# A change to a kernel

A Trainium2 kernel in raw Bass. Each change is traced through the code before it is run; then its result is given, and at the end why.

## The inputs

From the reference program:

~~~python
D_MODEL = 2048
BATCH = 1
SEQ = 256
DEPTH = 1
CHUNK = 64
N_MEM = 256
NORM_EPS = 1e-6
NEG_INF = -1e30
A_HEADS = 8
A_HEAD_DIM = 128
A_WIDTH = A_HEADS * A_HEAD_DIM
A_LEFT_CHUNKS = 8
A_BAND = (A_LEFT_CHUNKS + 1) * CHUNK
REL_CLIP = 128
B_HEADS = 16
B_HEAD_DIM = 64
B_WIDTH = B_HEADS * B_HEAD_DIM
DECAY_LORA = 64
ICLR_LORA = 64
GN_EPS = 64e-5
C_HEADS = 4
C_HEAD_DIM = 256
C_WIDTH = C_HEADS * C_HEAD_DIM
IN_SPLITS = (A_WIDTH,) * 4 + (B_WIDTH,) * 4 + (DECAY_LORA, ICLR_LORA) + (C_WIDTH,) * 2 + (D_MODEL,) * 3
IN_COLS = sum(IN_SPLITS)
BRANCH_WIDTH = D_MODEL // 2
N_BRANCH = 3
ATTN_HEAD_DIM = 128
ATTN_HEADS = BRANCH_WIDTH // ATTN_HEAD_DIM
ATTN_WIDTH = ATTN_HEADS * ATTN_HEAD_DIM
MOBA_BLOCK = 256
MOBA_TOPK = 3
QUERY_CHUNK = 64
GLA_HEADS = 4
GLA_VAL_DIM = BRANCH_WIDTH // GLA_HEADS
GLA_KEY_DIM = GLA_VAL_DIM // 2
GLA_KEY_WIDTH = GLA_HEADS * GLA_KEY_DIM
GLA_VAL_WIDTH = GLA_HEADS * GLA_VAL_DIM
GLA_GATE_RANK = 16
GLA_GATE_TAU = 16.0
GLA_CHUNK = 64
def setup_inputs(seed=0):
    out = dict(first_inputs(seed))
    for name, value in second_inputs(seed + 1).items():
        if name != "x":
            out[name + "_2"] = value
    return out
def setup_inputs(seed=0):
    import zlib
    import numpy as np
    out = dict(_drawn_inputs(seed))
    spreads = {}
    factors = {'a_q_g': 8.0,
     'a_k_g': 7.344,
     'b_mu_w': 29.662,
     'b_k_k': 62.408,
     'b_ln_b': 6.51,
     'mem_norm_g': 8.0,
     'c_q_g': 8.0,
     'c_k_g': 8.0,
     'gla_b_2': 8.0,
     'gla_norm_w_2': 23.996,
     'norm2_w_2': 4.585,
     'final_norm_w_2': 8.481,
     'a_rel_bias': 3.554,
     'b_k_a': 3.817}
    for name, (base, spread) in spreads.items():
        noise = np.random.default_rng([zlib.crc32(name.encode()), seed]).standard_normal(out[name].shape)
        drawn = base * np.exp(spread * noise) if base else spread * noise
        out[name] = jnp.asarray(drawn.astype(out[name].dtype))
    for name, factor in factors.items():
        out[name] = (out[name] * factor).astype(out[name].dtype)
    return out
~~~

## The kernel

This version passes the check below. Parts that the changes do not touch are left out, as marked.

~~~python
from collections import Counter, namedtuple
from contextlib import ExitStack
import numpy as np
import concourse.bass as bass
from concourse import mybir
ALU = mybir.AluOpType
ACT = mybir.ActivationFunctionType
F32 = mybir.dt.float32
F32R = mybir.dt.float32r
U8 = mybir.dt.uint8
AX = mybir.AxisListType.X
P = 128
T = 256
D = 2048
KD = D // P
BW = 1024
KB = BW // P
CHUNK = 64
NC = T // CHUNK
# ... lines 20 to 25 left out
EPS = 1e-6
GN_EPS = 64e-5
# ... lines 28 to 34 left out
KINDS = {"wide": (2, 4), "rows": (2, 4), "pair": (2, 4), "trio": (2, 3), "narrow": (4, 1)}
DMAS = {"wide": 1, "rows": 1, "pair": 2, "trio": 2, "narrow": 1}
def plan_stream():
# ... lines 38 to 41 left out
    def values(body, *at):
        return [b._replace(kind="rows") if j in at else b for j, b in enumerate(body)]
    def wide(w, col, n, operand, evac, kt=KD, kind="wide"):
        return [Block(w, kt, kind, col + 512 * j, operand, evac, j) for j in range(n)]
    def rows(w, col, n, operand, evac, kt=KD):
        return wide(w, col, n, operand, evac, kt, "rows")
    def gated(w, gate_col, up, evac):
        return [b for j in range(4) for b in (
            Block(w, KD, "rows", gate_col + 512 * j, "h", "gate", j),
            Block(up, KB, "rows", 512 * j, "y", evac, j))]
    phase("lora", [Block("w_in", KD, "narrow", LORA_COL, "h", "lora", 0)])
    for p in range(-1, KB):
        if p + 1 < KB:
            phase(f"B{p + 1}", [Block("w_in", KD, "pair", B_COL + P * (p + 1), "h", "rwkv", p + 1)])
        if p >= 0:
            phase(f"A{p}", [Block("w_in", KD, "rows" if p in (4, 5) else "wide", A_COL + 512 * p, "h", "a_cols", p)])
# ... lines 58 to 63 left out
    phase("gate_c", rows("w_in", GC_COL, 4, "h", "gate_c"))
    phase("up_c", rows("w_up_c", 0, 4, "y", "merge_c", KB))
    phase("o", rows("w_o", 0, 4, "h", "residual"))
# ... lines 67 to 73 left out
    phase("gate_3", rows("w_in_2", M_COL + 4096, 4, "h", "gate_3"))
    phase("up_3", rows("w_br_conv_2", 0, 4, "y", "merge_3", KB))
    phase("o2", rows("w_out_2", 0, 4, "h", "residual"))
    phase("ffn", [b for i in range(NF) for b in (
        Block("w_ffn_gate_2", KD, "rows", 512 * i, "h", "ffn_gate", i),
        Block("w_ffn_up_2", KD, "rows", 512 * i, "h", "ffn_up", i))])
    phase("ffn_down", rows("w_ffn_down_2", 0, 4, "f", "residual", KF))
    units, first = [], []
    for m, b in enumerate(blocks):
        first.append(len(units))
        units.extend((m, u) for u in range(b.kt // KINDS[b.kind][0]))
    return blocks, phases, units, first
ROWS1 = [("mem_norm_g", 16)]
ROWS2 = [("b_mu_rkv", 24), ("b_w0", 8), ("b_a0", 8), ("b_k_k", 8), ("b_k_a", 8), ("b_r_k", 8), ("b_ln_w", 8),
         ("b_ln_b", 8), ("a_q_g", 1), ("a_k_g", 1), ("c_q_g", 2), ("c_k_g", 2), ("gla_b_2", 4), ("gla_norm_w_2", 2),
         ("conv_w_2", 24), ("b_mu_w", 1)]
N_ROW_DMAS = len(ROWS1) + len(ROWS2) + 1
HEAD0 = {"a": 0, "c": 8, "q": 12}
TURN_AT = 1
STEPS = ([("prod", 2)] + [(f"{s}{l}", q) for l in range(1, LEVELS) for s, q in (("g", 2), ("x", 3))]
         + [(f"{s}{c}", q) for c in range(NC) for s, q in (("w", 1), ("u", 2), ("s", 2 if c < NC - 1 else 0))]
         + [("o", 2), ("mean", 3), ("kk", 2), ("var", 10)])
FIRST_STEPS = [("o", 5), ("kk", 6), ("var", 5)]
def plan_fill():
    upto, n = {}, 0
    for p in range(-1, KB):
        for step, quarters in FIRST_STEPS if p < 0 else STEPS:
            n += quarters
            upto[p, step] = n
    return upto
CROSS = {"norm_g": 0, "merged": 4, "norm1_w_2": 8, "merged_2": 12, "norm2_w_2": 16, "ffn": 20}
def build(nc, dram, out):
    blocks, phases, units, first = plan_stream()
    n_units = len(units)
    landed = []
    for n, (m, _) in enumerate(units):
        landed.append((landed[n - RING] if n >= RING else 0) + 16 * DMAS[blocks[m].kind])
    def last_unit(m):
        return first[m + 1] - 1 if m + 1 < len(first) else n_units - 1
    with ExitStack() as ctx:
        sem_of = {}
        def sem(name):
            if name not in sem_of:
                sem_of[name] = ctx.enter_context(nc.semaphore(name))
            return sem_of[name]
# ... lines 119 to 128 left out
        ident = sb("ident", [P, P])
        ones = sb("ones", [P, P])
        blk = sb("blk", [P, P])
# ... lines 132 to 142 left out
        small = sb("small", [P, 32])
# ... lines 144 to 158 left out
        def area(kb, *shape):
            at, size = int(kb * 256), int(np.prod(shape))
            assert at + size <= ARENA, (kb, shape)
            v = arena[:, at:at + size]
# ... lines 163 to 165 left out
        v1, v2, at = {}, {}, 0
        for name, rows in ROWS1:
            v1[name], at = at, at + rows
        n_rows1, at = at, 0
        for name, rows in ROWS2:
            v2[name], at = at, at + rows
        n_rows2 = at
# ... lines 173 to 176 left out
        gp = ctx.enter_context(nc.psum_tensor("gp", [P, 2, UNIT], F32))
        ps = ctx.enter_context(nc.psum_tensor("ps", [P, 4, 512], F32))
        psA, psB, psC, psD = (ps[:, b, :] for b in range(4))
        psCD = ps[:, 2:4, :].rearrange("p a b -> p (a b)")
        cross = [ps[:, 2 * e:2 * e + 2, :].rearrange("p a b -> p (a b)") for e in range(2)]
        rows1, rows2 = area(16, P), area(16.5, P)
        n_x, n_junk = [area(64, 2, 512), area(68, 2, 512)], area(72, 2, 512)
        g_x = [area(56 + 4 * j, 2, 512) for j in range(4)]
        a_q, a_k, a_v, a_z = area(0, KB, T), area(8, KB, T), area(16, 2, BW), area(24, KB, T)
        r_raw = [area(32, 4, T + 1), area(36.25, 4, T + 1)]
        lora, lora_x = area(40.5, T + 1), area(41.75, T)
        r_d, r_rkv, w2a2 = area(42.75, 3, T), area(45.75, 3, T), area(48.75, 2, BW)
        r_sg, r_aa, r_kk, r_sq, r_rs = (area(56.75 + j, T) for j in range(5))
        r_bo = area(40.5, T)
        r_cs, r_cm0, r_e1, r_e2 = (area(61.75 + 1.125 * j, NC, CHUNK + 1) for j in range(4))
        r_ar, r_bt, r_kt, r_rk = area(66.25, NC, 2 * CHUNK), area(68.25, T), area(69.25, T), area(70.25, T)
        r_cm, r_x, r_xt, r_g = (area(71.25 + j, NC, CHUNK) for j in range(4))
        r_akr, r_arb = area(75.25, NC, 2 * CHUNK), area(77.25, NC, CHUNK)
        r_vt, r_btt, r_ktt = (area(78.25 + j, NC, CHUNK) for j in range(3))
# ... lines 196 to 202 stand in the diff
        a_bias, a_hankel = [area(64, 2, T), area(66, 2, T)], [area(68, T), area(69, T)]
        ext = area(70, 384)[0:8, :]
        hn_sq, hn_rs = area(64, UNIT), area(68, UNIT)
        c_q, c_z = area(72, KB, T), area(56, KB, T)
        sig_c, sig_3 = area(0, 4 * UNIT), area(56, 4 * UNIT)
        mem_rows = [area(16, D), area(64, D)]
        mem_t = [area(24, UNIT), area(28, UNIT)]
        c_k, c_v = area(24, KB, T), area(64, 2, BW)
        c_sq, c_rs = area(48, UNIT), area(52, UNIT)
        c_bias = area(80, 2, T)
        q_qk = area(0, 2 * 2 * UNIT)
        q_q, q_k, q_v = area(0, KB, T), area(8, KB, T), area(16, 2, BW)
        q_bias, q_dist = [area(32, 2, T), area(34, 2, T)], area(36, 2, T)
        l_q, l_k, l_z = area(24, 4, T), area(28, 4, T), area(72, KB, T)
        l_down, l_up, l_v = area(80, T), area(81, 512), area(56, 2, BW)
        v_raw = [area(0, 3, T), area(3, 3, T)]
        v_cu, v_y, v_t = area(6, T + 2), area(8, KB, T), area(16, T)
        l_kv, l_e1, l_e2, l_qin, l_kin = area(17, T), area(20, T), area(21, T), area(22, T), area(23, T)
        l_exp, l_log, l_cs = area(68, 4 * T), area(48, 4 * T), area(52, 4 * T)
# ... lines 222 to 229 left out
        def level_mask(v, l):
            return v[:].rearrange("p (b w) -> p b w", w=1 << l).unsqueeze(1).to_broadcast([P, NC, CHUNK // (2 << l), 1 << l])
        def each(v, n, w):
            return v.unsqueeze(1).to_broadcast([P, n, w])
        block = ctx.enter_context(nc.Block())
        class Seen:
            def __init__(self, eng):
                self.eng, self.n = eng, Counter()
            def need(self, name, k=1):
                self.n[name] += k
                self.eng.wait_ge(sem(name), self.n[name])
# ... lines 241 to 252 left out
            def fill(k=1):
                for _ in range(k):
                    if todo:
                        unit(todo.pop(0))
# ... lines 257 to 261 left out
            def fill(p, step):
                while todo and todo[0] - first_todo < upto[p, step] // 4:
                    unit(todo.pop(0))
# ... lines 265 to 276 left out
        def source(b, u):
# ... lines 278 to 282 left out
            if b.kind in ("wide", "rows"):
# ... lines 284 to 287 left out
        def _(sp):
# ... lines 289 to 309 left out
            for name, rows in ROWS1:
                src = dram[name]
                src = src.rearrange("l (r c) -> (l r) c", c=P) if len(src.shape) == 2 else src.rearrange("(r c) -> r c", c=P)
                sp.dma_start(rows1[v1[name]:v1[name] + rows, :], src).then_inc(sem("rows_landed"), 16)
            n_dma = len(ROWS1)
            for name, rows in ROWS2:
                at = v2[name]
                if name == "b_mu_w":
                    sp.dma_start(rows2[at:at + 1, 0:64], dram["b_mu_w"]).then_inc(sem("rows_landed"), 16)
                    sp.dma_start(rows2[at:at + 1, 64:128], dram["b_mu_a"]).then_inc(sem("rows_landed"), 16)
# ... lines 320 to 325 left out
                sp.dma_start(rows2[at:at + rows, :], src).then_inc(sem("rows_landed"), 16)
# ... lines 327 to 344 left out
        def _(pool):
            seen = Seen(pool)
            def link(ins):
                ins.then_inc(sem("pool_step"), 1)
                seen.need("pool_step")
            pool.memset(ident[:], 0.0)
            link(pool.memset(small[:], 0.0))
            link(pool.memset(small[:, 24:25], EPS))
            link(pool.memset(small[:, 25:26], GN_EPS))
            pool.affine_select(out=ident[:], in_=ident[:], compare_op=ALU.not_equal, fill=1.0, base=0,
                               pattern=[[-1, P]], channel_multiplier=1).then_inc(sem("ident_ready"), 1)
            pool.memset(ones[:], 1.0)
            link(pool.memset(blk[:], 0.0))
            link(pool.memset(blk[0:64, 0:64], 1.0))
            pool.memset(blk[64:128, 64:128], 1.0).then_inc(sem("ones_ready"), 1)
# ... lines 360 to 366 left out
            def mask(dst, *selects, fold=True):
# ... lines 368 to 370 left out
                for k, (view, op, base, pattern, mult) in enumerate(selects):
# ... lines 372 to 389 left out
            link(pool.tensor_tensor(eye[:], ident[:, 0:CHUNK], ident[:, CHUNK:P], ALU.add))
# ... lines 391 to 447 left out
        def _(act):
            seen = Seen(act)
            def root(dst, src, eps=EPS):
                at = {EPS: 24, GN_EPS: 25, 0.0: 26}[eps]
                act.activation(dst, src, ACT.Sqrt, bias=small[:, at:at + 1]).then_inc(sem("root_ready"), 1)
# ... lines 453 to 531 left out
            def cross_high(dst):
                seen.need("cross_turned")
                act.activation(dst, cross[(seen.n["cross_turned"] - 1) % 2], ACT.Copy).then_inc(sem("cross_hi"), 1)
            def row_sums(j, sq, ready):
# ... lines 536 to 539 left out
                for a in range(2):
                    ins = act.activation(sq[:, a, :], xr[:, a, 512 * j:512 * j + 512], ACT.Square, scale=D ** -0.5,
                                         accum_out=stat[:, 4 * a + j:4 * a + j + 1])
                ins.then_inc(sem("row_sums"), 1)
            def row_root():
                seen.need("row_mean")
                root(stat[:, 8:10], stat[:, 8:10])
# ... lines 547 to 555 left out
            def up_and_project(up, project, sq, next_high=False):
                m0, m1 = phases[up][0], phases[project][0]
                for m in range(m0, m1 + 4):
# ... lines 559 to 564 left out
                    if m >= m1:
                        row_sums(m - m1, sq, lambda j: wait_evacuated(act, m1 + j))
# ... lines 567 to 569 left out
            def heads_norm(src, size, buf, rs, fill, fills, ready=lambda half: None):
                for half in range(2):
# ... lines 572 to 581 left out
                    root(rs[:, 0:w], psCD[:, 0:w])
                    fill(fills)
            def attention(which, n_heads, dt, fill, fills):
                h0 = HEAD0[which]
                for h in range(n_heads + 1):
                    if h < n_heads:
# ... lines 588 to 590 left out
                        for tt in range(2):
                            k = 2 * (g % 2) + tt
                            ins = act.activation(s[:, tt, :], s[:, tt, :], ACT.Exp, bias=small[:, k:k + 1],
                                                 accum_out=small[:, 4 + k:5 + k])
                        ins.then_inc(sem("exp_done"), 1)
                    if h:
                        split_y(g0=h - 1, dt=dt)
                    fill(fills)
            def split_y(g0, dt):
                seen.need("y_t")
                act.activation(y_hi[:, g0 * dt:g0 * dt + dt, :].rearrange("p a b -> p (a b)"), att_t[:, 0:dt * T],
                               ACT.Copy).then_inc(sem("y_hi"), 1)
            def pair_begin(p):
                fill(p - 1, "o")
                act.wait_ge(sem("lora_z"), p + 1)
                act.activation(r_sg, psA[:, 0:T], ACT.Sigmoid, bias=g2("b_w0", p))
                act.activation(r_aa, psA[:, T:2 * T], ACT.Sigmoid, bias=g2("b_a0", p)).then_inc(sem("sigmoids"), 1)
                act.wait_ge(sem("kk_ready"), p + 1)
                act.activation(r_sq, r_kk, ACT.Square).then_inc(sem("kk_sq"), 1)
                if p:
# ... lines 611 to 617 stand in the diff
                act.activation(r_e1[:, :, :], r_cm0[:, :, :], ACT.Exp, scale=-KAPPA)
                act.activation(r_e2[:, :, :], r_cm0[:, :, :], ACT.Exp, scale=KAPPA).then_inc(sem("decays"), 1)
                fill(p - 1, "var")
            def deviation(p):
                act.wait_ge(sem("dev_ready"), p + 1)
# ... lines 623 to 629 stand in the diff
            def pair(p):
                fill(p, "prod")
                for l in range(1, LEVELS):
                    act.wait_ge(sem("g_done"), p * (LEVELS - 1) + l)
                    act.activation(one_of_pair(r_g, l, 1), packed(psB, l), ACT.Copy).then_inc(sem("g_read"), 1)
                    if l == 1 and p:
                        pair_end(p - 1)
                    fill(p, f"g{l}")
                for c in range(NC):
                    fill(p, f"w{c}")
                act.wait_ge(sem("o_done"), p + 1)
                act.activation(r_o, psB[:, 0:T], ACT.Copy).then_inc(sem("o_read"), 1)
            act.wait_ge(sem("ident_ready"), 1)
            act.activation(small[:, 27:28], small[:, 26:27], ACT.Sqrt)
            for j in range(4):
                row_sums(j, n_junk, lambda j: act.wait_ge(sem(f"x_landed{j}"), 16))
            hi(0)
            row_root()
            hi(1)
# ... lines 649 to 662 left out
            variance(KB - 1)
# ... lines 664 to 674 left out
            for a in range(2):
                act.wait_ge(sem(f"mem_landed{a}"), 16)
                for q in range(2):
                    if a:
                        act.wait_ge(sem("mem_sums"), q + 1)
                    act.activation(mem_t[q], mem_rows[a][:, q * UNIT:(q + 1) * UNIT], ACT.Square, scale=D ** -0.5,
                                   accum_out=small[:, 20 + 2 * a + q:21 + 2 * a + q]).then_inc(sem("mem_sums"), 1)
                fill(1)
            act.wait_ge(sem("mem_mean"), 1)
            root(small[:, 28:30], small[:, 28:30])
# ... lines 685 to 710 left out
            seen.need("act_step")
            act.activation(l_exp, l_exp, ACT.Exp, scale=-1.0).then_inc(sem("act_step"), 1)
            seen.need("act_step")
            act.activation(l_exp, l_exp, ACT.Ln, bias=1.0).then_inc(sem("gla_ln"), 1)
            fill(4)
            def decays(h):
# ... lines 717 to 720 left out
            decays(0)
            for h in range(4):
                fill(5)
                act.wait_ge(sem("gla_o"), h + 1)
                act.activation(l_sq[:, :, :].rearrange("p a b -> p (a b)"), psC, ACT.Square, scale=1.0 / 16).then_inc(sem("gla_sq"), 1)
                fill(5)
                act.wait_ge(sem("gla_ss"), h + 1)
                root(l_rs, psD[:, 0:T])
                fill(2)
                seen.need("gla_y")
                act.activation(y_hi[:, 2 * h:2 * h + 2, :].rearrange("p a b -> p (a b)"), l_y, ACT.Copy).then_inc(sem("y_hi"), 1)
                if h < 3:
                    decays(h + 1)
# ... lines 734 to 760 left out
        def _(dve):
            seen = Seen(dve)
            def link(ins):
                ins.then_inc(sem("dve_step"), 1)
                seen.need("dve_step")
            def inverse_root(dst, least=None):
                seen.need("root_ready")
                if least is not None:
                    link(dve.tensor_scalar(dst, dst, least, None, ALU.max))
                link(dve.reciprocal(dst, dst))
# ... lines 771 to 823 left out
            def cross_low(dst, rounded):
                seen.need("cross_hi")
                dve.tensor_tensor(dst, cross[(seen.n["cross_hi"] - 1) % 2], rounded.bitcast(F32), ALU.subtract).then_inc(sem("cross_lo"), 1)
            dve_n = Counter()
            def row_scales():
                seen.need("row_sums", 4)
                dve.tensor_reduce(stat[:, 8:10], stat[:, 0:8].rearrange("p (a b) -> p a b", b=4), AX, ALU.add).then_inc(sem("row_mean"), 1)
            def norm(fill, k, lead=0):
# ... lines 832 to 839 left out
                inverse_root(stat[:, 8:10])
                seen.need("gain_landed", 16)
# ... lines 842 to 854 left out
            def up_and_project(up, project, next_rows=False):
                m0, m1 = phases[up][0], phases[project][0]
                for m in range(m0, m1 + 4):
# ... lines 858 to 864 left out
                    if next_rows and m >= m1:
                        j = m - m1
                        if j == 0:
                            seen.need("gain_landed", 16)
                        wait_evacuated(dve, m)
                        cols = gain[:, 512 * j:512 * j + 512].unsqueeze(1).to_broadcast([P, 2, 512])
                        dve.tensor_tensor(g_x[j], piece(xr, j), cols, ALU.mult).then_inc(sem("norm_rows"), 1)
            def heads_norm(dst, gain, per_head, rs, fill, fills):
                for half in range(2):
                    seen.need("root_ready")
                    for hd in range(4 // per_head):
                        r = rs[:, hd * T:(hd + 1) * T]
                        link(dve.reciprocal(r, r))
# ... lines 878 to 884 left out
            def attention(which, n_heads, dt, biases, z, fill, fills):
                h0 = HEAD0[which]
                scale = (dt * P) ** -0.5
                def scores(h):
# ... lines 889 to 899 left out
                    link(dve.tensor_reduce(small[:, 8 + k:10 + k], s[:, :, :], AX, ALU.max))
                    dve.tensor_scalar(small[:, k:k + 2], small[:, 8 + k:10 + k], -1.0, None, ALU.mult).then_inc(sem("max_ready"), 1)
                scores(0)
                for h in range(n_heads):
# ... lines 904 to 908 left out
                    link(dve.reciprocal(small[:, 4 + k:6 + k], small[:, 4 + k:6 + k]))
                    for tt in range(2):
                        ins = dve.tensor_scalar(s[:, tt, :], s[:, tt, :], small[:, 4 + k + tt:5 + k + tt], None, ALU.mult)
# ... lines 912 to 920 left out
                    if z is None:
                        dve.tensor_copy(att_t[:, 0:dt * T], psB[:, 0:dt * T]).then_inc(sem("y_t"), 1)
                    else:
                        dve.tensor_tensor(att_t[:, 0:dt * T], psB[:, 0:dt * T], zz, ALU.mult).then_inc(sem("y_t"), 1)
                    low_y(y_hi[:, h * dt:h * dt + dt, :], y_lo[:, h * dt:h * dt + dt, :], att_t[:, 0:dt * T])
            def low_y(h, l, src):
                seen.need("y_hi")
# ... lines 928 to 931 left out
            def pair_begin(p):
                raw = r_raw[p % 2]
                wait_evacuated(dve, phases[f"B{p}"][0])
                for q in (1, 0, 2):
                    ins = dve.scalar_tensor_tensor(r_rkv[:, q, :], raw[:, q, 0:T], g2("b_mu_rkv", 8 * q + p),
                                                   r_d[:, q, :], ALU.mult, ALU.add)
                ins.then_inc(sem("shift_done"), 1)
                dve.wait_ge(sem("shift_done"), p + 1)
                r, k, v = (r_rkv[:, q, :] for q in range(3))
                dve.tensor_scalar(r_kk, k, g2("b_k_k", p), None, ALU.mult).then_inc(sem("kk_ready"), 1)
                if p:
                    deviation(p - 1)
                dve.wait_ge(sem("sigmoids"), p + 1)
                for c in range(NC):
                    ins = dve.tensor_tensor_scan(r_cs[:, c, 1:CHUNK + 1], ones[:, 0:CHUNK], r_sg[:, c * CHUNK:(c + 1) * CHUNK],
                                                 0.0, ALU.mult, ALU.add)
                link(ins)
                dve.tensor_tensor(r_cm0[:, :, :], r_cs[:, :, :],
                                  r_cs[:, :, CHUNK // 2:CHUNK // 2 + 1].to_broadcast([P, NC, CHUNK + 1]), ALU.subtract)\
                    .then_inc(sem("mid_ready"), 1)
                link(dve.tensor_scalar(r_af, r_aa, g2("b_k_a", p), one_minus_ka[:, p:p + 1], ALU.mult, ALU.add))
# ... lines 953 to 960 stand in the diff
                dve.tensor_tensor(r_ar[:, :, CHUNK:2 * CHUNK], two(r), r_e1[:, :, 1:CHUNK + 1], ALU.mult)
                dve.tensor_tensor(two(r_bt), two(r_aa), r_e2[:, :, 1:CHUNK + 1], ALU.mult).then_inc(sem("ab_ready"), 1)
                dve.tensor_tensor(two(r_kt), two(r_o2), r_e2[:, :, 1:CHUNK + 1], ALU.mult)
                dve.tensor_tensor(small[:, 16:19], r_e1[:, 0:3, CHUNK], r_e2[:, 1:4, 0], ALU.mult).then_inc(sem("kr_ready"), 1)
                dve.wait_ge(sem("kr_ready"), p + 1)
                fill(p - 1, "var")
            def deviation(p):
# ... lines 968 to 976 stand in the diff
            def pair(p):
                if p == 0:
                    dve.wait_ge(sem("masks_ready"), 1)
                dve.wait_ge(sem("inverse_reset"), p + 1)
                dve.wait_ge(sem("prod_b"), p + 1)
                both = lambda v: v.rearrange("p (a b) -> p a b", b=2 * CHUNK)
                dve.copy_predicated(one_of_pair(r_xt, 0, 1), level_mask(m_level_t[0], 0), one_of_pair(both(psA)[:, :, 0:CHUNK], 0, 1))
                dve.wait_ge(sem("prod_ab"), p + 1)
                dve.copy_predicated(r_cm[:, :, :], each(m_strict[:], NC, CHUNK), two(psD[:, 0:T])).then_inc(sem("ab_read"), 1)
                dve.copy_predicated(one_of_pair(r_x, 0, 0), level_mask(m_level[0], 0), one_of_pair(two(psD[:, 0:T]), 0, 0))
                dve.copy_predicated(r_arb[:, :, :], each(m_upper[:, CHUNK:2 * CHUNK], NC, CHUNK), both(psA)[:, :, CHUNK:2 * CHUNK])
                dve.wait_ge(sem("prod_k"), p + 1)
                dve.copy_predicated(r_akr[:, :, :], each(m_upper[:], NC, 2 * CHUNK), both(psC)).then_inc(sem("k_read"), 1)
                if p:
                    pair_end(p - 1)
                for l in range(1, LEVELS):
                    n = p * (LEVELS - 1) + l
                    if l == 2 and p:
                        low_y(y_hi[:, p - 1, :], y_lo[:, p - 1, :], r_t)
                    dve.wait_ge(sem("xg_done"), n)
                    ins = dve.copy_predicated(one_of_pair(r_xt, l, 1), level_mask(m_level_t[l], l), packed(psC, l))
                    if l < LEVELS - 1:
                        ins = dve.copy_predicated(one_of_pair(r_x, l, 0), level_mask(m_level[l], l), packed(psD, l))
                    ins.then_inc(sem("x_ready"), 1)
                    if l == 2:
# ... lines 1002 to 1004 left out
                        dve.tensor_copy(r_vt[:, :, :], two(psA[:, 0:T]))
                        dve.tensor_copy(r_btt[:, 0:3, :], two(psA[:, T:T + 3 * CHUNK])).then_inc(sem("vb_copied"), 1)
                    if l == 3:
                        dve.wait_ge(sem("k_turned"), p + 1)
                        dve.tensor_copy(r_ktt[:, 0:3, :], two(psA[:, 0:3 * CHUNK])).then_inc(sem("k_copied"), 1)
                    fill(p, f"x{l}")
                for c in range(NC):
# ... lines 1012 to 1014 left out
                    dve.tensor_copy(r_u[:, c, :], psC[:, 0:CHUNK]).then_inc(sem("u_read"), 1)
                    if c < NC - 1:
                        scale = small[:, 16 + c:17 + c]
                        dve.wait_ge(sem("s_done"), 3 * p + c + 1)
                        if c == 0:
                            ins = dve.tensor_scalar(r_s[:, 0, :], psD[:, 0:CHUNK], scale, None, ALU.mult)
                        else:
                            ins = dve.scalar_tensor_tensor(r_s[:, c, :], psD[:, 0:CHUNK], scale, r_sf[:, c - 1, :], ALU.mult, ALU.add)
                        ins.then_inc(sem("s_read"), 1)
                        if c < NC - 2:
                            dve.wait_ge(sem("s_read"), 3 * p + c + 1)
                            link(dve.tensor_scalar(r_sf[:, c, :], r_s[:, c, :], small[:, 17 + c:18 + c], None, ALU.mult))
                        fill(p, f"s{c}")
                dve.wait_ge(sem("bonus_done"), p + 1)
                dve.tensor_tensor(r_bo, psD[:, 0:T], r_rkv[:, 2, :], ALU.mult).then_inc(sem("bonus_read"), 1)
                dve.wait_ge(sem("bonus_read"), p + 1)
            fill = filler(unit, ["lora", "B0"])
            norm(fill, 1, LEAD)
            fill(2)
            dve.wait_ge(sem("vec_turned"), 1)
            dve.tensor_copy(vec1[:, 0:n_rows1], psA[:, 0:n_rows1])
            link(dve.tensor_copy(vec2[:, 0:n_rows2], psA[:, P:P + n_rows2]))
            dve.tensor_scalar(one_minus_mu[:], vec2[:, v2["b_mu_rkv"]:v2["b_mu_rkv"] + 24], -1.0, 1.0, ALU.mult, ALU.add)
            dve.tensor_scalar(one_minus_ka[:], vec2[:, v2["b_k_a"]:v2["b_k_a"] + 8], -1.0, 1.0, ALU.mult, ALU.add)\
                .then_inc(sem("vec_ready"), 1)
            dve.wait_ge(sem("vec_ready"), 1)
            wait_evacuated(dve, 0)
            dve.wait_ge(sem("zeros_ready"), 1)
            link(dve.tensor_tensor(lora_x, lora[:, 0:T], lora[:, 1:T + 1], ALU.subtract))
            dve.scalar_tensor_tensor(lora_x, lora_x, g2("b_mu_w"), lora[:, 1:T + 1], ALU.mult, ALU.add).then_inc(sem("lora_shifted"), 1)
            fill.drain()
            fill = planned(unit)
            pair_begin(0)
            for p in range(KB):
                pair(p)
# ... lines 1050 to 1055 stand in the diff
            fill = filler(unit, ["gate_b"])
            heads_norm(a_q, "a_q_g", 1, hn_rs, fill, 5)
            heads_norm(a_k, "a_k_g", 1, hn_rs, fill, 5)
            fill.drain()
            fill = filler(unit, ["C"])
            wait_evacuated(dve, phases["C"][0] - 1)
            attention("a", 8, 1, a_bias, a_z, fill, 4)
            fill.drain()
            fill = filler(unit, ["gate_a"])
            fill(10)
            dve.wait_ge(sem("mem_sums"), 4)
            sums = small[:, 20:24].rearrange("p (a b) -> p a b", b=2)
            dve.tensor_tensor(small[:, 28:30], sums[:, :, 0], sums[:, :, 1], ALU.add).then_inc(sem("mem_mean"), 1)
            inverse_root(small[:, 28:30])
            for a in range(2):
                dve.tensor_scalar(mem_rows[a], mem_rows[a], small[:, 28 + a:29 + a], None, ALU.mult).then_inc(sem("mem_scaled"), 1)
                fill(1)
            fill.drain()
            def mem_low(q):
                seen.need("mem_hi")
# ... lines 1076 to 1078 left out
            for q in range(4):
                if q >= 2:
                    dve.wait_ge(sem("mem_lo"), q - 1)
                for g in range(2):
                    seen.need("turned")
                    src = ps[:, (seen.n["turned"] - 1) % 2, :]
# ... lines 1085 to 1120 left out
            for h in range(4):
# ... lines 1122 to 1128 left out
                dve.copy_predicated(l_at[:, :, :], each(m_gla[:], 2, P), psB[:, 0:T].rearrange("p (a b) -> p a b", b=P))
                dve.tensor_copy(l_kt[:, :, :].rearrange("p a b -> p (a b)"), psB[:, T:2 * T]).then_inc(sem("gla_a_read"), 1)
                for c in range(3):
                    dve.wait_ge(sem("gla_kv"), 3 * h + c + 1)
                    src = psA[:, T:2 * T] if c % 2 == 0 else psD[:, T:2 * T]
# ... lines 1134 to 1140 left out
                inverse_root(l_rs)
                for e in range(2):
                    ins = dve.scalar_tensor_tensor(l_y[:, e * T:(e + 1) * T], psC[:, e * T:(e + 1) * T],
# ... lines 1144 to 1156 left out
            def scale_piece(j):
                seen.need("row_sums")
# ... lines 1159 to 1162 left out
            for m in range(m0, m1 + 4):
                for n in block_units(m):
# ... lines 1165 to 1167 left out
                    if n == first[m0] + 1:
                        seen.need("root_ready")
                        dve.reciprocal(stat[:, 8:10], stat[:, 8:10]).then_inc(sem("scale_ready"), 1)
# ... lines 1171 to 1175 left out
                if m == m1 + 1:
                    seen.need("gain_landed", 16)
                if m > m1:
                    scale_piece(m - m1 - 1)
            seen.need("row_sums")
            dve.tensor_reduce(stat[:, 8:10], stat[:, 0:8].rearrange("p (a b) -> p a b", b=4), AX, ALU.add).then_inc(sem("row_mean"), 1)
            seen.need("root_ready")
            dve.reciprocal(stat[:, 8:10], stat[:, 8:10]).then_inc(sem("root_final"), 1)
            seen.need("root_final")
# ... lines 1185 to 1190 left out
        def _(pe):
            seen = Seen(pe)
# ... lines 1193 to 1196 left out
            def unit(n, part=None):
# ... lines 1198 to 1209 left out
                across = 2 if b.kind == "rows" else tiles
# ... lines 1211 to 1214 left out
                for j in sorted({j for j, _ in steps}):
                    k = u * k_tiles + j
                    if b.kind == "rows":
# ... lines 1218 to 1225 left out
                    for c in [c for i, c in steps if i == j]:
                        o = gp[:, s, c * T:(c + 1) * T]
                        at = (j * tiles + c) * P
                        wh, wl = w_hi[:, slot, at:at + P], w_lo[:, slot, at:at + P]
# ... lines 1230 to 1238 left out
                def fill(p, step):
                    while todo and total - len(todo) < upto[p, step]:
                        n, part = todo.pop(0)
                        unit(n, part=part)
# ... lines 1243 to 1262 left out
            def turn_rows(e, src):
                if e >= 2:
                    pe.wait_ge(sem("cross_lo"), e - 1)
                for c in range(4):
                    for a in range(2):
                        ins = pe.transpose(cross[e % 2][:, c * T + a * P:c * T + (a + 1) * P], src[:, a, c * P:(c + 1) * P], ident[:])
# ... lines 1269 to 1294 left out
            def turn(batches):
                for tiles in batches:
                    if pe_n["turn"] >= 2:
                        pe.wait_ge(sem("turn_copied"), pe_n["turn"] - 1)
                    bank = ps[:, pe_n["turn"] % 2, :]
                    for j, src in enumerate(tiles):
                        ins = pe.transpose(bank[:, j * P:(j + 1) * P], src, ident[:])
# ... lines 1302 to 1304 left out
            def heads_norm(per_head, buf, fill, fills):
                for _ in range(2):
                    seen.need("hn_sq")
# ... lines 1308 to 1316 left out
            def attention(which, n_heads, dt, q, k, v, fill, fills):
                h0 = HEAD0[which]
                def scores(h):
# ... lines 1320 to 1322 left out
                    for tt in range(2):
                        for d in range(dt):
                            ins = pe.matmul(ps[:, 2 + g % 2, tt * T:(tt + 1) * T], q[:, h * dt + d, tt * P:(tt + 1) * P],
# ... lines 1326 to 1328 left out
                for h in range(n_heads):
# ... lines 1330 to 1336 left out
                    for tt in range(2):
                        for kt in range(2):
                            ins = pe.transpose(psA[:, kt * T + tt * P:kt * T + (tt + 1) * P],
                                               att_s[g % 2][:, tt, kt * P:(kt + 1) * P], ident[:])
                    ins.then_inc(sem("p_turned"), 1)
                    fill(fills - fills // 2)
                    pe.wait_ge(sem("pt_copied"), g + 1)
                    if h:
                        pe.wait_ge(sem("y_t"), HEAD0[which] + h)
                    for d in range(dt):
                        for kt in range(2):
                            at = (h * dt + d) * P
                            ins = pe.matmul(psB[:, d * T:(d + 1) * T], v[:, kt, at:at + P], att_pt[:, kt, :],
                                            start=(kt == 0), stop=(kt == 1))
                    ins.then_inc(sem("pv_done"), 1)
            heads = [slice(0, 64), slice(64, 128)]
            chunk = lambda c: slice(c * CHUNK, (c + 1) * CHUNK)
            def on_heads(out, *terms):
                for i, (left, right) in enumerate(terms):
# ... lines 1356 to 1361 stand in the diff
                pe.matmul(psA[:, T:2 * T], w2a2[:, 1, cols], lora_x[:, :], start=True, stop=True).then_inc(sem("lora_z"), 1)
                fill(p - 1, "o")
                if p:
# ... lines 1365 to 1381 stand in the diff
                    ins = on_heads(psA[:, 2 * c * CHUNK:2 * (c + 1) * CHUNK], (r_bt[:, chunk(c)], r_ar[:, c, :]))
                ins.then_inc(sem("prod_b"), 1)
                for c in range(NC):
                    ins = on_heads(psD[:, chunk(c)], (r_ar[:, c, 0:CHUNK], r_bt[:, chunk(c)]))
                ins.then_inc(sem("prod_ab"), 1)
                pe.wait_ge(sem("kr_ready"), p + 1)
                for c in range(NC):
                    ins = on_heads(psC[:, 2 * c * CHUNK:2 * (c + 1) * CHUNK], (r_kt[:, chunk(c)], r_ar[:, c, :]))
                ins.then_inc(sem("prod_k"), 1)
                fill(p, "prod")
                for l in range(1, LEVELS):
                    n = p * (LEVELS - 1) + l
                    if l == 1:
                        pe.wait_ge(sem("ab_read"), p + 1)
                    else:
                        pe.wait_ge(sem("x_ready"), n - 1)
                    for t in range(NC):
                        ins = on_heads(packed(psB, l)[:, t], (r_cm[:, t, :], one_of_pair(r_xt, l, 1)[:, t]))
                    ins.then_inc(sem("g_done"), 1)
# ... lines 1401 to 1416 left out
                    for t in range(NC):
                        ins = on_heads(packed(psC, l)[:, t], (r_x[:, t, :], one_of_pair(r_g, l, 1)[:, t]))
                    if l < LEVELS - 1:
                        for t in range(NC):
                            ins = on_heads(packed(psD, l)[:, t], (r_g[:, t, :], one_of_pair(r_x, l, 0)[:, t]))
# ... lines 1422 to 1424 left out
                for c in range(NC):
                    at, rt = r_ar[:, c, 0:CHUNK], r_ar[:, c, CHUNK:2 * CHUNK]
                    ak, rk = r_akr[:, c, 0:CHUNK], r_akr[:, c, CHUNK:2 * CHUNK]
                    state = []
                    if c:
                        pe.wait_ge(sem("s_read"), 3 * p + c)
                        state = [(at, r_s[:, c - 1, :])]
                    on_heads(psA[:, 0:CHUNK], (ak, r_vt[:, c, :]), *state).then_inc(sem("w_done"), 1)
# ... lines 1433 to 1436 left out
                    on_heads(psC[:, 0:CHUNK], (r_xt[:, c, :], r_w[:, c, :])).then_inc(sem("u_done"), 1)
                    fill(p, f"u{c}")
                    pe.wait_ge(sem("u_read"), NC * p + c + 1)
                    if c < NC - 1:
                        on_heads(psD[:, 0:CHUNK], (r_btt[:, c, :], r_u[:, c, :]), (r_ktt[:, c, :], r_vt[:, c, :]))\
                            .then_inc(sem("s_done"), 1)
                    else:
                        pe.matmul(psD[:, 0:T], blk[:], r_rk, start=True, stop=True).then_inc(sem("bonus_done"), 1)
                    if c:
                        state = [(r_s[:, c - 1, :], rt)]
                    ins = on_heads(psB[:, chunk(c)], (r_vt[:, c, :], rk), (r_u[:, c, :], r_arb[:, c, :]), *state)
                    fill(p, f"s{c}")
                ins.then_inc(sem("o_done"), 1)
            pe.wait_ge(sem("ident_ready"), 1)
            fill = filler(unit, ["lora", "B0"])
            norm("norm_g", fill, 1)
            fill(2)
            pe.wait_ge(sem("rows_landed"), 16 * N_ROW_DMAS)
            pe.transpose(psA[:, 0:n_rows1], rows1[0:n_rows1, :], ident[0:n_rows1, 0:n_rows1])
            pe.transpose(psA[:, P:P + n_rows2], rows2[0:n_rows2, :], ident[0:n_rows2, 0:n_rows2]).then_inc(sem("vec_turned"), 1)
            pe.wait_ge(sem("ones_ready"), 1)
            fill.drain()
            pe.wait_ge(sem("lora_ready"), 1)
            pe.wait_ge(sem("w2_landed"), 32)
            fill = planned_quarters()
            pair_begin(0)
            for p in range(KB):
                pair(p)
                if p + 1 < KB:
                    pair_begin(p + 1)
            fill(KB - 1, "o")
# ... lines 1468 to 1473 stand in the diff
            heads_norm(1, hn_sq, fill, 5)
            fill.drain()
            fill = filler(unit, ["C"])
            pe.wait_ge(sem("hn_done"), 4)
            attention("a", 8, 1, a_q, a_k, a_v, fill, 4)
            fill.drain()
            run(unit, "gate_a")
            pe.wait_ge(sem("mem_scaled"), 2)
            turn([[mem_rows[a][:, t * P:(t + 1) * P] for t in (2 * g, 2 * g + 1) for a in range(2)] for g in range(8)])
            run(unit, "mem")
            fill = filler(unit, ["gate_c"])
            heads_norm(2, c_sq, fill, 2)
            heads_norm(2, c_sq, fill, 2)
            wait_evacuated(pe, phases["mem"][0] + 2)
            wait_evacuated(pe, phases["mem"][0] + 3)
            fill(2)
            pe.wait_ge(sem("hn_done"), 8)
            pe.wait_ge(sem("turn_copied"), pe_n["turn"])
            attention("c", 4, 2, c_q, c_k, c_v, fill, 6)
# ... lines 1493 to 1510 left out
            for h in range(4):
                pe.wait_ge(sem("gla_in"), h + 1)
                for tt in range(2):
                    pe.matmul(psB[:, tt * P:(tt + 1) * P], l_kin[:, tt * P:(tt + 1) * P], l_qin[:, tt * P:(tt + 1) * P],
                              start=True, stop=True)
                for tt in range(2):
                    ins = pe.transpose(psB[:, T + tt * P:T + (tt + 1) * P], l_kin[:, tt * P:(tt + 1) * P], ident[:])
# ... lines 1518 to 1522 left out
                for c in range(3):
# ... lines 1524 to 1526 left out
                    pe.matmul((psA if c % 2 == 0 else psD)[:, T:2 * T], l_kt[half, c // 2, :], l_v[half, c // 2, h * T:(h + 1) * T],
                              start=True, stop=True).then_inc(sem("gla_kv"), 1)
                for e in range(2):
                    for tt in range(2):
                        at = h * T + e * P
                        pe.matmul(psC[:, e * T + tt * P:e * T + (tt + 1) * P], l_v[:, tt, at:at + P], l_at[:, tt, :],
                                  start=(e == 0 and tt == 0), stop=(tt == 0), skip_group_check=True)
                fill(4)
                pe.wait_ge(sem("gla_s"), 3 * h + 3)
                for e in range(2):
                    for c in range(1, 4):
                        ins = pe.matmul(psC[:, e * T + 64 * c:e * T + 64 * c + 64], l_s[c - 1][:, e * P:(e + 1) * P],
# ... lines 1539 to 1542 left out
                for e in range(2):
                    ins = pe.matmul(psD[:, 0:T], ones[:], l_sq[:, e, :], start=(e == 0), stop=(e == 1))
# ... lines 1545 to 1574 left out
~~~

## The check

Each version is built for the chip and then run in the instruction-level simulator with its race detector on. The run must end, and the outputs must be finite and agree with the reference within bounds. A version can fail by a data race, a semaphore race, a deadlock, NaN or inf, wrong values, a read of memory that it has not written, or a refusal by the build. The simulator fills memory that was never written with NaN and refuses most reads of bytes that still belong to an earlier tile.

## Change 1, to the kernel above

~~~diff
--- before.py
+++ after.py
@@ -196,7 +196,8 @@
         r_s = area(81.25, 3, CHUNK)
         r_w, r_u, r_sf = (v.rearrange("p (a b) -> p a b", b=CHUNK) for v in (r_bt, r_kt, r_rs))
         r_o, r_af, r_o2 = r_bt, r_d[:, 0, :], r_d[:, 1, :]
-        r_dd, r_dsq, r_var = (v[:, :, :].rearrange("p a b -> p (a b)") for v in (r_vt, r_btt, r_ktt))
+        r_dd, r_dsq = (v[:, :, :].rearrange("p a b -> p (a b)") for v in (r_vt, r_btt))
+        rt_kk, rt_var = small[:, 0:4], small[:, 4:8]
         r_t = r_dsq
         mg, sig, prod = area(32, 2, D), area(48, UNIT), area(52, UNIT)
         att_s, att_pt, att_t = [area(48, 2, T), area(50, 2, T)], area(52, 2, T), area(54, 2 * T)
@@ -611,7 +612,7 @@
                     deviation(p - 1)
                 fill(p - 1, "kk")
                 act.wait_ge(sem("kk_sum"), p + 1)
-                root(r_rs, psB[:, 0:T], 0.0)
+                root(rt_kk, psB[:, T:T + 4], 0.0)
                 if p:
                     variance(p - 1)
                 act.wait_ge(sem("mid_ready"), p + 1)
@@ -623,7 +624,7 @@
                 act.activation(r_dsq, r_dd, ACT.Square, scale=1.0 / 8).then_inc(sem("dev_sq"), 1)
             def variance(p):
                 act.wait_ge(sem("var_done"), p + 1)
-                root(r_var, psC[:, T:2 * T], GN_EPS)
+                root(rt_var, psC[:, T:T + 4], GN_EPS)
             def pair_end(p):
                 act.wait_ge(sem("rwkv_t"), p + 1)
                 act.activation(y_hi[:, p, :], r_t, ACT.Copy).then_inc(sem("y_hi"), 1)
@@ -953,8 +954,13 @@
                 link(dve.tensor_tensor(r_o2, k, r_af, ALU.mult))
                 link(dve.scalar_tensor_tensor(r_rk, r, g2("b_r_k", p), r_o2, ALU.mult, ALU.mult))
                 fill(p - 1, "o")
-                inverse_root(r_rs, 1e-12)
-                link(dve.tensor_tensor(r_kk, r_kk, r_rs, ALU.mult))
+                seen.need("root_ready")
+                link(dve.tensor_scalar(rt_kk, rt_kk, 1e-12, None, ALU.max))
+                dve.reciprocal(rt_kk, rt_kk).then_inc(sem("kk_root"), 1)
+                if p:
+                    variance(p - 1)
+                dve.wait_ge(sem("kk_spread"), p + 1)
+                link(dve.tensor_tensor(r_kk, r_kk, psB[:, 0:T], ALU.mult))
                 link(dve.tensor_tensor(r_aa, r_kk, r_aa, ALU.mult))
                 dve.wait_ge(sem("decays"), p + 1)
                 dve.scalar_tensor_tensor(r_ar[:, :, 0:CHUNK], two(r_kk), -1.0, r_e1[:, :, 0:CHUNK], ALU.mult, ALU.mult)
@@ -968,9 +974,12 @@
                 dve.wait_ge(sem("mean_done"), p + 1)
                 dve.scalar_tensor_tensor(r_dd, psC[:, 0:T], -1.0 / 64, r_o, ALU.mult, ALU.add).then_inc(sem("dev_ready"), 1)
                 dve.wait_ge(sem("dev_ready"), p + 1)
+            def variance(p):
+                seen.need("root_ready")
+                dve.reciprocal(rt_var, rt_var).then_inc(sem("var_root"), 1)
             def pair_end(p):
-                inverse_root(r_var)
-                link(dve.tensor_tensor(r_dd, r_dd, r_var, ALU.mult))
+                dve.wait_ge(sem("var_spread"), p + 1)
+                link(dve.tensor_tensor(r_dd, r_dd, psD[:, T:2 * T], ALU.mult))
                 link(dve.tensor_scalar(r_dd, r_dd, g2("b_ln_w", p), g2("b_ln_b", p), ALU.mult, ALU.add))
                 link(dve.tensor_tensor(r_dd, r_dd, r_bo, ALU.add))
                 dve.tensor_tensor(r_t, r_dd, r_raw[p % 2][:, 3, 1:T + 1], ALU.mult).then_inc(sem("rwkv_t"), 1)
@@ -1050,6 +1059,7 @@
                 if p + 1 < KB:
                     pair_begin(p + 1)
             deviation(KB - 1)
+            variance(KB - 1)
             pair_end(KB - 1)
             low_y(y_hi[:, KB - 1, :], y_lo[:, KB - 1, :], r_t)
             fill.drain()
@@ -1356,6 +1366,20 @@
                     for hh in heads:
                         ins = pe.matmul(out[hh], left[hh], right[hh], start=(i == 0), stop=(i == len(terms) - 1))
                 return ins
+            def head_sums(bank, sq):
+                for tt in range(2):
+                    at = T + 2 * tt
+                    ins = pe.matmul(bank[:, at:at + 2], sq[:, tt * P:(tt + 1) * P], blk[:, 0:P:CHUNK], start=True, stop=True)
+                return ins
+            def spread(out, rows):
+                for tt in range(2):
+                    for h, hh in enumerate(heads):
+                        row = rows[:, 2 * tt + h:2 * tt + h + 1].to_broadcast([P, CHUNK])
+                        ins = pe.matmul(out[hh, tt * P:(tt + 1) * P], row, ident[:], start=True, stop=True)
+                return ins
+            def spread_variance(p):
+                pe.wait_ge(sem("var_root"), p + 1)
+                spread(psD[:, T:2 * T], rt_var).then_inc(sem("var_spread"), 1)
             def pair_begin(p):
                 cols = slice(p * P, (p + 1) * P)
                 pe.matmul(psA[:, 0:T], w2a2[:, 0, cols], lora_x[:, :], start=True, stop=True)
@@ -1365,17 +1389,21 @@
                     mean(p - 1)
                     fill(p - 1, "mean")
                 pe.wait_ge(sem("kk_sq"), p + 1)
-                pe.matmul(psB[:, 0:T], blk[:], r_sq, start=True, stop=True).then_inc(sem("kk_sum"), 1)
+                head_sums(psB, r_sq).then_inc(sem("kk_sum"), 1)
                 fill(p - 1, "kk")
                 if p:
                     variance(p - 1)
+                pe.wait_ge(sem("kk_root"), p + 1)
+                spread(psB[:, 0:T], rt_kk).then_inc(sem("kk_spread"), 1)
                 fill(p - 1, "var")
+                if p:
+                    spread_variance(p - 1)
             def mean(p):
                 pe.wait_ge(sem("o_read"), p + 1)
                 pe.matmul(psC[:, 0:T], blk[:], r_o, start=True, stop=True).then_inc(sem("mean_done"), 1)
             def variance(p):
                 pe.wait_ge(sem("dev_sq"), p + 1)
-                pe.matmul(psC[:, T:2 * T], blk[:], r_dsq, start=True, stop=True).then_inc(sem("var_done"), 1)
+                head_sums(psC, r_dsq).then_inc(sem("var_done"), 1)
             def pair(p):
                 pe.wait_ge(sem("ab_ready"), p + 1)
                 for c in range(NC):
@@ -1468,6 +1496,7 @@
             mean(KB - 1)
             fill(KB - 1, "mean")
             variance(KB - 1)
+            spread_variance(KB - 1)
             fill.drain()
             fill = filler(unit, ["gate_b"])
             heads_norm(1, hn_sq, fill, 5)
~~~

### Trace

1. The diff in order.
   - `r_var` over `r_ktt` goes. `rt_kk = small[:, 0:4]` and `rt_var = small[:, 4:8]` arrive.
   - ACT takes roots from `psB[:, T:T + 4]` and `psC[:, T:T + 4]`.
   - DVE `pair_begin`: new `kk_root`, `variance(p - 1)`, a wait on `kk_spread`, and a product with `psB[:, 0:T]`.
   - DVE `variance` is new. `pair_end` waits `var_spread` and reads `psD[:, T:2 * T]`.
   - DVE tail: `variance(KB - 1)`.
   - PE: `head_sums`, `spread` and `spread_variance` are new. `pair_begin`, `variance` and the tail use them.

2. Is the arithmetic right? `head_sums` has stationary `sq[:, tt*P:(tt+1)*P]` (K=128, M=128 tokens) and moving `blk[:, 0:P:CHUNK]`, which is columns 0 and 64, shape [128, 2]. For tt=0 the output is columns 256:258, for tt=1 258:260. Each token partition gets its two head sums. In `spread`, the stationary is `rows[:, c:c+1]` broadcast to [128, 64] and the moving operand is `ident` [128, 128], so out[m, n] = rows[n]. With tt=1, h=1 the column is 3 and the target is partitions 64:128, tokens 128:256. This matches the layout of `head_sums`. The factors ones, 1/8 squared and GN_EPS are unchanged, and the values are finite, so the zeros of `ident` bring no NaN.

3. Are the operands legal? Outputs start at partitions 0 and 64, both column tile positions, and stay in one bank. The stationary operand's partitions come from dim 0, with the zero step in the free dimension. Each new DVE product has one PSUM input. `psB` gets several `start=True` matmuls, but none accumulates across calls. The Trainium skill's PSUM page says that `first_mm` clears bits and not data, so columns 0:T and T:T+4 do not harm each other's bytes.

4. Are the small columns free? Pool zeroes `small`, and the bias columns are 24, 25 and 26. The pair loop writes 16:19. Attention uses 0:12, but starts after the last `pair_end` on DVE, which waits `var_spread`; ACT's Exp there follows `max_ready`. Columns 0:8 have no printed user during the pairs.

5. Do the `root_ready` counts agree? For p=0 ACT makes one increment, and DVE needs one. For p=1 ACT makes `kk`, then `variance(0)`; DVE needs one for `rt_kk`, then one in `variance(0)`. At p=7 the order is the same, and the tail adds one on each side. No wait takes the wrong root.

6. Is `rt_kk` overwritten too early? PE reads it in `spread` for p. ACT writes it again after `kk_sum` reaches p+2, an increment on a later PE matmul, and matmuls complete in program order. `rt_var` is rewritten after the next `var_done`, also a later matmul. DVE's in-place steps are linked, or carry the semaphore that PE waits on. Both are ordered.

7. Is there a wait cycle? PE at p=1: `mean(0)`, `kk_sq`, sums, fill "kk", `variance(0)`, then `kk_root` >= 2. DVE reaches that reciprocal after `deviation(0)`, `sigmoids`, fill "o" and the root; PE has issued all that these need. DVE then needs the variance root, whose `var_done` PE raised before waiting. PE raises `kk_spread`, and DVE goes on to `kr_ready` and fill "var". PE's fill "var" comes after `kk_spread`, so DVE can reach its own fill for it. `var_root` was raised before `kk_spread` was awaited, and `pair_end` comes after PE's `spread_variance`. At the tail PE sends sums, ACT the root, DVE `var_root`, PE `var_spread`. No cycle shows.

8. Bank `psB`: PE writes T:T+4 after `mean` waited `o_read`. ACT reads; PE writes 0:T only after `kk_root`, which follows that root. DVE reads after `kk_spread`. PE's next `psB` write is level 1, after `ab_read` from a later DVE instruction. Ordered, as a whole bank. In `psC`, `var_done`, the root and `var_root` come before `kr_ready`, so `prod_k` is ordered after ACT's read.

9. Bank `psD`, write side. `spread_variance(p - 1)` writes columns 256:512. DVE's bonus read of p-1 came before `kk_ready`, so before `kk_sq` and this write. `prod_ab` then writes 0:256 on the same engine, and DVE reads both halves later.

10. Bank `psD`, read side, at p=1. DVE does `copy_predicated(r_akr...)` with `k_read`, then `pair_end(0)`: wait `var_spread` >= 1, read `psD[:, T:2 * T]`. What holds PE's next `psD` write behind this read? PE at l=1 waits `ab_read` >= 2, raised before `pair_end`. It writes `packed(psB, 1)`, raises `g_done`, then writes `packed(psC, 1)` and `packed(psD, 1)`. ACT raises `g_read` before its own `pair_end(0)`, so that says nothing of DVE's. A wait on `k_read`, if the omitted lines hold it, is also raised before the read. DVE's next increment towards PE, `x_ready`, comes after `pair_end`, but PE first needs it at l=2. So no printed line orders the level 1 `psD` matmuls after the DVE read.

11. Does it matter when the columns differ? `packed` is left out, so byte overlap cannot be told. But both accesses are in the same bank on all four quadrants. The PSUM page of the Trainium skill says that a TensorE write and a VectorE read on one bank and quadrant collide even at disjoint columns, and that guarding goes by bank. Before the change `pair_end` touched no PSUM, so the schedule needed no such order. Lines 1401 to 1416 are left out and could hold another wait; a wait on `rwkv_t` there would have had no printed purpose in the old code.

12. Other places. With `r_var` gone, `r_ktt` loses an early user. `r_t` still lies in `r_btt`, and `low_y` waits `y_hi` before `r_btt` is rewritten. After the last pair `heads_norm` writes `psCD`; the ACT lines between are left out.

13. Weighing: arithmetic, counts and waits hold. The weak place is `link(dve.tensor_tensor(r_dd, r_dd, psD[:, T:2 * T], ALU.mult))` against PE's level 1 `packed(psD, l)` for p from 1 to 7. In time the DVE read probably ends first, since PE has a fill and the `psC` matmuls before it, so a pass stays possible if only real overlap or bytes count. An unordered pair on one bank is the likeliest first failure.

Verdict before the run: it fails with a data race (chance of passing: 40 in 100).

### Result

The version failed with a data race.

~~~text
PsumBankConflict: PSUM bank conflict (core 0): PE WRITE(ps) and the earlier DVE READ(ps) both use PSUM bank 7, partitions 0-31, and nothing orders them: the earlier instruction is DVE instruction #135 and engine PE is only synchronized with DVE instructions through #134.
Prior Instruction I-6547 : DVE TensorTensor wait:S[var_spread]>=1 out=[dt.float32@arena_set+20032:[[21248, 128], [1, 256]]] in=[dt.float32@arena_set+20032:[[21248, 128], [1, 256]], dt.float32@ps_set+1792:[[2048, 128], [1, 256]]] op=AluOpType.mult  update:S[dve_step]++1
Current Instruction I-11311 :  PE Matmult out=[dt.float32@ps_set+1536:[[2048, 64], [1, 32]]] in=[dt.float32@arena_set+18496:[[21248, 64], [4, 16], [1, 2]], dt.float32@arena_set+19008:[[21248, 64], [1, 64]]] start_tensor_calc=True stop_tensor_calc=True tile_size=(64, 64) tile_position=(0, 0) 
~~~

## Trying a fix

Step 10 found this. Bank 7 is `psD`: the prior DVE read, I-6547, is `pair_end`'s product with `psD[:, T:2 * T]`, and PE's I-11311 is a level 1 `packed(psD, l)` matmul, ordered only through DVE #134, not #135. A repair needs PE to wait for `rwkv_t`.

~~~diff
--- before.py
+++ after.py
@@ -1446,4 +1446,6 @@
                         ins = on_heads(packed(psC, l)[:, t], (r_x[:, t, :], one_of_pair(r_g, l, 1)[:, t]))
                     if l < LEVELS - 1:
+                        if l == 1 and p:
+                            pe.wait_ge(sem("rwkv_t"), p)
                         for t in range(NC):
                             ins = on_heads(packed(psD, l)[:, t], (r_g[:, t, :], one_of_pair(r_x, l, 0)[:, t]))
~~~

In `pair(p)`, DVE raises `rwkv_t` to p after the linked `psD` read, so the wait orders level 1 behind it. PE has already raised `var_spread` and `prod_k`, and `pair_end` calls no fill, so no cycle appears. The next increment follows on DVE itself. After the last pair, `heads_norm` also writes `psCD`; its order likely comes through ACT's left-out `pair_end` and `hn_sq`. That and the values of the new sums are the remaining risk. Chance of passing: 85 in 100.

The patched version passed the check.

The run confirms that `rwkv_t` puts the level 1 `psD` matmuls behind the DVE read; the patched version was not run on a chip. It cures the fault and keeps the whole change, but those matmuls also wait for the three operations in `pair_end` after the read, an overlap given up. So the repair did not need `rwkv_t` itself: a wait for a new semaphore raised by the product would do, and would order less. The forecast's ACT path to the final `psCD` write is still in part a guess, though the check passed: the wait for `rwkv_t` in ACT's `pair_end` is printed, but its call after the last pair is left out.

## Why change 1 failed

The deciding rule is the one on the PSUM page of the Trainium skill: a TensorE write and a VectorE read in one bank and quadrant at once collide, even at disjoint columns. Before the change `pair_end` read `r_var` in SBUF and touched no PSUM, so no order between it and level 1 was needed for the bank. A chip can be harmed whenever the two overlap; how often was not run.

The trace in hindsight. Steps 10 and 11 decided it, and both hold: the order was missing, and the bank is the unit. The run of change 1 settles two doubts: no wait in the left-out lines orders the pair, and the reported write does not overlap the read's bytes. Step 13's "probably ends first" is about time: the message does list the read as the earlier of this pair in the simulator, but that puts no order between the two on a chip. The patched version passed, so the arithmetic and counts that step 13 trusted met the check; step 12's left-out ACT lines stay unseen.

To carry over. When an SBUF operand becomes a PSUM operand at an old place in the program, find the wait that orders the next matmul into the same bank and quadrant behind that read, whatever columns it writes.
